# Extra Tensor-engine warm-up transposes, with a zeroed tile and pacing waits, in the kernel's opening phase

A Trainium2 kernel in raw Bass, reviewed for correctness before it was run.

## The reference

~~~python
import math
import jax, jax.numpy as jnp
from jax import lax
import numpy as np
D_MODEL = 2048
BATCH = 1
SEQ = 256
DEPTH = 1
CHUNK = 64
Q_BLOCK = 128
MIX_WIDTH = D_MODEL
MLA_HEADS = 8
MLA_Q_RANK = 512
MLA_KV_RANK = 256
MLA_NOPE_DIM = 128
MLA_ROPE_DIM = 64
MLA_V_DIM = 128
FOX_HEADS = 8
FOX_HEAD_DIM = 128
D_FF = 5632
MACARON_WEIGHT = 0.5
ROPE_THETA = 10000.0
EPS = 1e-6
N_MOD = 9
FOX_WIDTH = FOX_HEADS * FOX_HEAD_DIM
IN_SIZES = (MLA_Q_RANK, MLA_KV_RANK, MLA_ROPE_DIM, FOX_WIDTH, FOX_WIDTH, FOX_WIDTH, FOX_HEADS)
IN_WIDTH = sum(IN_SIZES)
IN_OFFSETS = tuple(int(v) for v in np.cumsum(IN_SIZES)[:-1])
kernel_name = "hybrid_mla_fox_macaron_adaln_block"
def rmsnorm(x, g):
    xf = x.astype(jnp.float32)
    xf = xf * lax.rsqrt(jnp.mean(xf * xf, axis=-1, keepdims=True) + EPS)
    return xf.astype(x.dtype) * g
def modulate(h, shift, scale):
    return h * (1 + scale[:, None, :]) + shift[:, None, :]
def swiglu(h, w_gate, w_up, w_down):
    return (jax.nn.silu(h @ w_gate) * (h @ w_up)) @ w_down
def rotary(x, pos):
    half = x.shape[-1] // 2
    inv = ROPE_THETA ** (-jnp.arange(half, dtype=jnp.float32) / half)
    ang = pos.astype(jnp.float32)[:, None] * inv[None, :]
    cos = jnp.cos(ang)[None, :, None, :].astype(x.dtype)
    sin = jnp.sin(ang)[None, :, None, :].astype(x.dtype)
    x1, x2 = x[..., :half], x[..., half:]
    return jnp.concatenate([x1 * cos - x2 * sin, x1 * sin + x2 * cos], axis=-1)
def blocked_attention(q, k, v, scale, logit_fn):
    S = q.shape[1]
    outs = []
    for i in range(S // Q_BLOCK):
        q0 = i * Q_BLOCK
        kv_len = q0 + Q_BLOCK
        s = jnp.einsum('bqhd,bkhd->bhqk', q[:, q0:kv_len], k[:, :kv_len]).astype(jnp.float32) * scale
        p = jax.nn.softmax(logit_fn(s, q0, kv_len), axis=-1)
        outs.append(jnp.einsum('bhqk,bkhd->bqhd', p.astype(v.dtype), v[:, :kv_len]))
    return jnp.concatenate(outs, axis=1)
def chunk_causal_logits(s, q0, kv_len):
    t = q0 + jnp.arange(Q_BLOCK)
    src = jnp.arange(kv_len)
    mask = (src[None, :] // CHUNK) <= (t[:, None] // CHUNK)
    return jnp.where(mask[None, None], s, -jnp.inf)
def hybrid_mixer(h, pos, w_in, b_forget, g_q_a, w_uq, g_kv_a, w_ukv, w_o):
    B, S, _ = h.shape
    proj = h @ w_in
    q_a, kv_a, k_pe, fq, fk, fv, f_logit = jnp.split(proj, IN_OFFSETS, axis=-1)
    q = (rmsnorm(q_a, g_q_a) @ w_uq).reshape(B, S, MLA_HEADS, MLA_NOPE_DIM + MLA_ROPE_DIM)
    kv = (rmsnorm(kv_a, g_kv_a) @ w_ukv).reshape(B, S, MLA_HEADS, MLA_NOPE_DIM + MLA_V_DIM)
    k_nope, v_mla = kv[..., :MLA_NOPE_DIM], kv[..., MLA_NOPE_DIM:]
    q_mla = jnp.concatenate([q[..., :MLA_NOPE_DIM], rotary(q[..., MLA_NOPE_DIM:], pos)], axis=-1)
    k_rope = rotary(k_pe[:, :, None, :], pos)
    k_mla = jnp.concatenate(
        [k_nope, jnp.broadcast_to(k_rope, (B, S, MLA_HEADS, MLA_ROPE_DIM))], axis=-1)
    o_mla = blocked_attention(q_mla, k_mla, v_mla,
                              1.0 / math.sqrt(MLA_NOPE_DIM + MLA_ROPE_DIM), chunk_causal_logits)
    log_f = jax.nn.log_sigmoid((f_logit + b_forget).astype(jnp.float32))
    cum = jnp.cumsum(log_f, axis=1).transpose(0, 2, 1)
    def fox_logits(s, q0, kv_len):
        bias = cum[:, :, q0:kv_len, None] - cum[:, :, None, :kv_len]
        t = q0 + jnp.arange(Q_BLOCK)
        mask = jnp.arange(kv_len)[None, :] <= t[:, None]
        return jnp.where(mask[None, None], s + bias, -jnp.inf)
    o_fox = blocked_attention(fq.reshape(B, S, FOX_HEADS, FOX_HEAD_DIM),
                              fk.reshape(B, S, FOX_HEADS, FOX_HEAD_DIM),
                              fv.reshape(B, S, FOX_HEADS, FOX_HEAD_DIM),
                              1.0 / math.sqrt(FOX_HEAD_DIM), fox_logits)
    o = jnp.concatenate([o_mla.reshape(B, S, MLA_HEADS * MLA_V_DIM),
                         o_fox.reshape(B, S, FOX_WIDTH)], axis=-1)
    return o @ w_o
def setup_inputs(seed: int = 0) -> dict:
    key = jax.random.key(seed)
    ks = jax.random.split(key, 32)
    f32 = jnp.float32
    L, D = DEPTH, D_MODEL
    def w(k, shape, fan_in, mult=1.0):
        return jax.random.normal(k, shape, f32) * (mult * fan_in ** -0.5)
    def gain(k, dim):
        return 1.0 + 0.05 * jax.random.normal(k, (L, dim), f32)
    return {
        "x": jax.random.normal(ks[0], (BATCH, SEQ, D), f32),
        "c": jax.random.normal(ks[1], (BATCH, D), f32),
        "w_ada": w(ks[2], (L, D, N_MOD * D), D, 0.5),
        "b_ada": 0.02 * jax.random.normal(ks[3], (L, N_MOD * D), f32),
        "g_ffn1_pre": gain(ks[4], D),
        "g_ffn1_post": gain(ks[5], D),
        "w1_gate": w(ks[6], (L, D, D_FF), D),
        "w1_up": w(ks[7], (L, D, D_FF), D),
        "w1_down": w(ks[8], (L, D_FF, D), D_FF),
        "g_mix_pre": gain(ks[9], D),
        "g_mix_post": gain(ks[10], D),
        "w_in": w(ks[11], (L, D, IN_WIDTH), D),
        "b_forget": jax.random.uniform(ks[12], (L, FOX_HEADS), f32, 1.0, 4.0),
        "g_q_a": gain(ks[13], MLA_Q_RANK),
        "w_uq": w(ks[14], (L, MLA_Q_RANK, MLA_HEADS * (MLA_NOPE_DIM + MLA_ROPE_DIM)), MLA_Q_RANK),
        "g_kv_a": gain(ks[15], MLA_KV_RANK),
        "w_ukv": w(ks[16], (L, MLA_KV_RANK, MLA_HEADS * (MLA_NOPE_DIM + MLA_V_DIM)), MLA_KV_RANK),
        "w_o": w(ks[17], (L, MIX_WIDTH, D), MIX_WIDTH),
        "g_ffn2_pre": gain(ks[18], D),
        "g_ffn2_post": gain(ks[19], D),
        "w2_gate": w(ks[20], (L, D, D_FF), D),
        "w2_up": w(ks[21], (L, D, D_FF), D),
        "w2_down": w(ks[22], (L, D_FF, D), D_FF),
    }
def reference(x, c, w_ada, b_ada, g_ffn1_pre, g_ffn1_post, w1_gate, w1_up, w1_down,
              g_mix_pre, g_mix_post, w_in, b_forget, g_q_a, w_uq, g_kv_a, w_ukv, w_o,
              g_ffn2_pre, g_ffn2_post, w2_gate, w2_up, w2_down):
    pos = jnp.arange(x.shape[1])
    cond = jax.nn.silu(c)
    for l in range(DEPTH):
        mod = cond @ w_ada[l] + b_ada[l]
        sh1, sc1, gt1, sh2, sc2, gt2, sh3, sc3, gt3 = jnp.split(mod, N_MOD, axis=-1)
        h = modulate(rmsnorm(x, g_ffn1_pre[l]), sh1, sc1)
        y = rmsnorm(swiglu(h, w1_gate[l], w1_up[l], w1_down[l]), g_ffn1_post[l])
        x = x + MACARON_WEIGHT * gt1[:, None, :] * y
        h = modulate(rmsnorm(x, g_mix_pre[l]), sh2, sc2)
        y = hybrid_mixer(h, pos, w_in[l], b_forget[l], g_q_a[l], w_uq[l], g_kv_a[l], w_ukv[l], w_o[l])
        x = x + gt2[:, None, :] * rmsnorm(y, g_mix_post[l])
        h = modulate(rmsnorm(x, g_ffn2_pre[l]), sh3, sc3)
        y = rmsnorm(swiglu(h, w2_gate[l], w2_up[l], w2_down[l]), g_ffn2_post[l])
        x = x + MACARON_WEIGHT * gt3[:, None, :] * y
    return x
_drawn_inputs = setup_inputs
def setup_inputs(seed=0):
    import zlib
    import numpy as np
    out = dict(_drawn_inputs(seed))
    spreads = {}
    factors = {'g_ffn1_pre': 5.306,
     'g_ffn1_post': 6.992,
     'g_mix_pre': 3.447,
     'g_mix_post': 3.882,
     'g_q_a': 8.0,
     'g_kv_a': 6.447,
     'g_ffn2_pre': 5.647,
     'g_ffn2_post': 8.0}
    for name, (base, spread) in spreads.items():
        noise = np.random.default_rng([zlib.crc32(name.encode()), seed]).standard_normal(out[name].shape)
        drawn = base * np.exp(spread * noise) if base else spread * noise
        out[name] = __import__('jax').numpy.asarray(drawn.astype(out[name].dtype))
    for name, factor in factors.items():
        out[name] = (out[name] * factor).astype(out[name].dtype)
    return out
~~~

## The kernel before

This version passed the check below.

Parts that the change does not touch are left out, as marked.

~~~python
from contextlib import ExitStack
import numpy as np
import concourse.bass as bass
from concourse import mybir
F32 = mybir.dt.float32
F32R = mybir.dt.float32r
BF16 = mybir.dt.bfloat16
ALU = mybir.AluOpType
ACT = mybir.ActivationFunctionType
AX_X = mybir.AxisListType.X
P = 128
SEQ = 256
TT = SEQ // P
D = 2048
KD = D // P
FF = 5632
Q_RANK, KV_RANK = 512, 256
NOPE, ROPE, DV = 128, 64, 128
HEADS = 8
CHUNK = 64
EPS = 1e-6
N_MOD = 9
IN_WIDTH = Q_RANK + KV_RANK + ROPE + 3 * HEADS * P + HEADS
NB = 512
FB = FF // NB
DB = D // NB
QK = NOPE + ROPE
MLA_SCALE = float(QK) ** -0.5
FOX_SCALE = float(P) ** -0.5
MASKED = -1e38
C_ID, C_TRI, C_ONE = 0, P, 2 * P
C_COS, C_SIN = 3 * P, 3 * P + TT * ROPE // 2
C_ALL = 3 * P + TT * ROPE
G_PRE = {"ffn1": 144, "mix": 176, "ffn2": 208}
G_POST = {"ffn1": 160, "mix": 192, "ffn2": 224}
G_QA, G_KV = 240, 244
V_ROWS = 246
RING = 8
HI_RING = 4
START_RING = 7
BY_PE = (1, 3, 7, 10, 13)
WIDE = NB // (2 * DB)
OPEN = 8
OPEN_FF = OPEN // 2
GROUPS = [(8, 12, 0), (12, 20, 4), (20, 24, 0), (24, 32, 4), (32, 36, 0)]
WOVEN = "WW" + 8 * "AW" + "AAW" + 36 * "AW" + "AAW"
# ... lines 47 to 112 left out
def build(nc, A, const, out):
    pl, tp, taken, order = make_plan()
    ctx = ExitStack()
    with ctx:
        def sb(name, shape, dt=F32):
            return ctx.enter_context(nc.sbuf_tensor(name, shape, dt))
        def sem(name):
            return ctx.enter_context(nc.semaphore(name))
# ... lines 121 to 127 left out
        with nc.sbuf_tensor("raw", [P, RING, 2, NB], F32) as raw:
# ... lines 129 to 138 left out
        with ExitStack() as mix:
            def mx(name, shape, dt=F32):
                return mix.enter_context(nc.sbuf_tensor(name, shape, dt))
# ... lines 142 to 158 left out
        with ExitStack() as start:
            start_acc = start.enter_context(nc.sbuf_tensor("start_acc", [P, 2, 2, NB], F32))
            start.enter_context(nc.sbuf_tensor("start_gap", [P, 8 * chunk], F32))
            part = [start.enter_context(nc.sbuf_tensor("part0", [P, OPEN_FF, TT, NB], F32))]
            start_raw = start.enter_context(nc.sbuf_tensor("start_raw", [P, START_RING, 2, NB], F32))
            part.append(start.enter_context(nc.sbuf_tensor("part1", [P, OPEN_FF, TT, NB], F32)))
        hid_hi = sb("hid_hi", [P, FF // P, SEQ], F32R)
        hid_lo = sb("hid_lo", [P, FF // P, SEQ], F32R)
        cst = sb("cst", [P, C_ALL])
        msk = sb("msk", [P, 3, P], BF16)
        gather = sb("gather", [P, DB, P])
        col = sb("col", [P, V_ROWS])
        ms = sb("ms", [P, TT])
        total = sb("total", [P, TT])
        eps = sb("eps", [P, 1])
        newton = sb("newton", [P, TT])
        warm = sb("warm", [P, 1])
        rstd = sb("rstd", [P, TT])
        forget = sb("forget", [P, KD, HEADS])
        fz = sb("fz", [P, 5, TT, HEADS])
        nbias = sb("nbias", [P, 2, TT])
        rsum = sb("rsum", [P, 2, TT])
        rinv = sb("rinv", [P, 2, TT])
        ident = cst[:, C_ID:C_ID + P]
        tri = cst[:, C_TRI:C_TRI + P]
        ones = cst[:, C_ONE:C_ONE + P]
        gate_mix = v_mla[:, :, :].rearrange("p t n -> p (t n)")
        q_rope = y[:, :, D - HEADS * ROPE:D]
        gate_ffn = y[:, 1, :]
        prob = y[:, 0, 0:4 * 3 * P].rearrange("p (n k) -> p n k", n=4)
        probT = y[:, 1, 0:2 * 3 * P].rearrange("p (n k) -> p n k", n=2)
        def score_bank(n):
            return pair[1 - n % 4 // 2][:, n % 2, :]
        pair = [ctx.enter_context(nc.psum_tensor(f"pair{i}", [P, TT, NB], F32)) for i in range(2)]
        tps = ctx.enter_context(nc.psum_tensor("tps", [P, 2, NB], F32))
        mps = ctx.enter_context(nc.psum_tensor("mps", [P, 2, NB], F32))
        raw_landed = [sem(f"raw_landed{i}") for i in range(RING)]
        small_landed = sem("small_landed")
        x_landed = sem("x_landed")
        c_landed = sem("c_landed")
        sel_landed = sem("sel_landed")
        sel_ready = sem("sel_ready")
        out_stored = sem("out_stored")
        hi_ready = sem("hi_ready")
        raw_used = sem("raw_used")
        w_used = sem("w_used")
        evac = [sem(f"evac{i}") for i in range(2)]
        t_full = sem("t_full")
        t_taken = {"v": sem("t_taken_v"), "a": sem("t_taken_a")}
        t_hi = sem("t_hi")
        h_ready = sem("h_ready")
        part_ready = sem("part_ready")
        sum_ready = sem("sum_ready")
        mod_ready = sem("mod_ready")
        gate_ready = sem("gate_ready")
        half_used = sem("half_used")
        sq_ready = sem("sq_ready")
        xsq_ready = sem("xsq_ready")
        ms_ready = sem("ms_ready")
        rstd_ready = sem("rstd_ready")
        ref_ready = sem("ref_ready")
        x_ready = sem("x_ready")
        xn_ready = sem("xn_ready")
        xn_ready_a = sem("xn_ready_a")
        cols_full = sem("cols_full")
        setup = sem("setup")
        chunk_scaled = sem("chunk_scaled")
        chunk_hi = sem("chunk_hi")
        chunk_lo = sem("chunk_lo")
        c_ready = sem("c_ready")
        gain_ready = sem("gain_ready")
        restored = sem("restored")
        turned = sem("turned")
        scaled = {"v": sem("scaled_v"), "a": sem("scaled_a")}
        start_landed = [sem(f"start_landed{i}") for i in range(START_RING)]
        start_used = sem("start_used")
        start_turned = sem("start_turned")
        start_sum = sem("start_sum")
        forget_landed = sem("forget_landed")
        forget_w_landed = sem("forget_w_landed")
        rot_ready = sem("rot_ready")
        fz_v = sem("fz_v")
        fz_a = sem("fz_a")
        cum_full = sem("cum_full")
        cum_ready = sem("cum_ready")
        score_full = sem("score_full")
        nbias_ready = sem("nbias_ready")
        exp_ready = sem("exp_ready")
        prob_ready = sem("prob_ready")
        o_full = sem("o_full")
        ohi_ready = sem("ohi_ready")
        o_ready = sem("o_ready")
        SMALL = 16 * 6
        doubled = [b.r_of(u) for b in pl["uq"] + pl["ukv"] for u in range(b.nw)]
        def landed(r, i=0, per=0):
            extra = sum(q <= r and q % RING == r % RING for q in doubled)
            return 16 * (r // RING + 1 + extra) + (i * (16 * per // RING) if per else 0)
        def plus(n, i, per):
            return n + i * per if per else n
        N_X0, N_Y1, N_X1, N_QA, N_KV, N_YM, N_XM, N_Y2 = 0, 1, 3, 4, 5, 6, 8, 9
        SQ = {N_Y1: 0, N_QA: 8, N_KV: 10, N_YM: 12, N_Y2: 20}
        XSQ = {N_X0: 0, N_X1: 4, N_XM: 8}
        XN = {"ffn1": 0, "mix": DB, "ffn2": 2 * DB}
        HR = {"ffn1": 0, "mix": 8, "qa": 16, "kv": 18, "ffn2": 19}
        TH = {}
        n_th = 0
        for k, n in (("mod1", 8), ("hid1", 2 * FB), ("modmix", 8), ("qa", 2), ("kv", 1), ("mod2", 8), ("hid2", 2 * FB)):
            TH[k] = n_th
            n_th += n
        XB = D // 2
        GATE = {"ffn1": 0, "mix": 1, "ffn2": 2}
        N_ATT = 2 * HEADS
        RUNS = {"gu1": [(b, 1) for b in range(OPEN_FF, FB)], "gu2": [(b, 1) for b in range(1, 6)] + [(6, FB - 6)]}
        def start_weight(w):
            for b in pl["pre"] + pl["gu1"]:
                if w < b.w_end:
                    return b, w - b.w
        FIRST = {"modmix": pl["win"][0], "mod2": pl["gu2"][0]}
        TURNED = {"modmix": 0, "mod2": 4}
        CHUNK0 = {"modmix": 1, "mod2": 2}
        def piece_bank(name, cp):
            if cp in (2, 3):
                return mps[:, cp - 2, :]
            if cp in (4, 5):
                return pair[(FIRST[name].g + 1) % 2][:, cp - 4, :]
            return tps[:, fill_of(name, cp) % 2, :]
        def fill_of(name, cp):
            return tp[name] + (cp if cp < 2 or name == "mod1" else cp - 4)
# ... lines 287 to 301 left out
        def _(sp):
# ... lines 303 to 342 left out
            for n in range(KD):
                load_start(n)
                if n == 4:
                    for t in range(TT):
                        sp.dma_start(x[:, t, :], A["x"][t * P:(t + 1) * P, :]).then_inc(x_landed, 16)
            for kind, n in woven(WOVEN):
                if kind == "A":
# ... lines 350 to 414 left out
        def _(act):
# ... lines 416 to 424 left out
            def square_x(k, n):
                t, c = n // 2, slice(n % 2 * XB, (n % 2 + 1) * XB)
                if k == N_X0:
                    act.wait_ge(x_landed, 16 * TT)
                else:
                    act.wait_ge(x_ready, 4 * {N_X1: 0, N_XM: 1}[k] + n + 1)
# ... lines 431 to 587 left out
            for f, gu, down in (("1", "gu1", "down1"), ("2", "gu2", "down2")):
# ... lines 589 to 684 left out
                for n in range(1, N_ATT + 6):
                    m = n - 6
                    if m >= 0:
                        act.wait_ge(o_full, m + 1)
                        nc.scalar.activation(h_hi[:, (m + HEADS) % N_ATT, :], mps[:, m % 2, 0:SEQ],
                                             ACT.Copy).then_inc(ohi_ready, 1)
                    m = n - 1
# ... lines 692 to 724 left out
        def _(dve):
# ... lines 726 to 758 left out
            def start_ada(n):
                e, j = divmod(n, KD)
                tile, total = start_raw[:, n % START_RING], start_acc[:, e % 2]
                dve.wait_ge(start_landed[n % START_RING], 16 * (n // START_RING + 1))
                if j == 0:
                    ins = nc.vector.tensor_scalar(total, tile, c_col[:, 1, 0:1], None, ALU.mult)
                else:
                    dve.drain()
                    ins = nc.vector.scalar_tensor_tensor(total, tile, c_col[:, 1, j:j + 1], total, ALU.mult, ALU.add)
                ins.then_inc(start_used, 1)
            def run(b, tasks=None, i=0, per=0, per_w=0, start=0, stop=None, n=NB, before=None):
# ... lines 770 to 781 left out
            def mod_columns(g):
                first, end, _ = GROUPS[g]
                c = slice(DB * first, DB * end)
                dve.wait_ge(sum_ready, g + 1)
                nc.vector.tensor_tensor(mod[:, c], mps[:, 0, 0:DB * (end - first)], col[:, c], ALU.add).then_inc(mod_ready, 1)
            def power(k, width, columns, t=slice(0, TT)):
                if k in XSQ:
# ... lines 789 to 857 left out
                lo(3)
                scale(4)
                weights(3)
                lo(4)
                weights(4)
                scale(6)
                lo(5)
                weights(5)
                lo(6)
                weights(6)
                lo(7)
                run(b, start=7)
            def gain_columns(v, pre):
                nc.vector.scalar_tensor_tensor(a_col[:], mod[:, (v + 1) * KD:(v + 2) * KD], 1.0,
                                               col[:, pre:pre + KD], ALU.add, ALU.mult)
                dve.drain()
                return mod[:, v * KD:(v + 1) * KD]
            def gate_columns(v, post, weight):
                nc.vector.scalar_tensor_tensor(g_col[:], mod[:, v * KD:(v + 1) * KD], weight,
                                               col[:, post:post + KD], ALU.mult, ALU.mult).then_inc(gate_ready, 1)
            def hidden(b, i=0, per_w=0, per_g=0):
                g = b.g + 1
                dve.wait_ge(evac[b.g % 2], plus(b.g // 2 + 1, i, per_g))
                dve.wait_ge(w_used, plus(b.w_end, i, per_w))
                for t in range(TT):
                    ins = nc.vector.tensor_tensor(s[:, t, :], s[:, t, :], pair[g % 2][:, t, :], ALU.mult)
                ins.then_inc(evac[g % 2], 1)
            def lo_hid(t0, th0, c0, i=0, per_t=0):
                for k in range(2):
                    dve.wait_ge(t_hi, plus(th0 + k + 1, i, per_t))
                    nc.vector.tensor_tensor(hid_lo[:, bass.ds(c0 + 2 * k, 2), :],
                                            tps[:, (t0 + k) % 2, :].rearrange("p (c t) -> p c t", c=2),
                                            hid_hi[:, bass.ds(c0 + 2 * k, 2), :],
                                            ALU.subtract).then_inc(t_taken["v"], 1)
            def evac_y(b, k, blk, gate, gate_fill, tiles=range(TT)):
                dve.wait_ge(t_taken["a"], taken[gate_fill][1])
                c = slice(blk * NB, (blk + 1) * NB)
                for t in tiles:
                    dve.wait_ge(sq_ready, SQ[k] + 2 * blk + t + 1)
                    ins = nc.vector.tensor_tensor(y[:, t, c], pair[b.g % 2][:, t, :], gate[:, c], ALU.mult)
                if t == TT - 1:
                    ins.then_inc(evac[b.g % 2], 1)
            def branch_end(b, k, gate, gate_fill, following=None):
                dve.wait_ge(t_taken["a"], taken[gate_fill][1])
                last = slice((DB - 1) * NB, DB * NB)
                for t in range(TT):
                    of_t = slice(t, t + 1)
                    power(k + t, D, DB, of_t)
                    ins = nc.vector.tensor_tensor(y[:, t, last], pair[b.g % 2][:, t, :], gate[:, last], ALU.mult)
                    if t == TT - 1:
                        ins.then_inc(evac[b.g % 2], 1)
                    refine(k + t, of_t)
                    width = XB if following is not None or t == 0 else NB
                    for h in range(D // width):
                        c = slice(h * width, (h + 1) * width)
                        nc.vector.scalar_tensor_tensor(x[:, t, c], y[:, t, c], rstd[:, of_t], x[:, t, c],
                                                       ALU.mult, ALU.add).then_inc(x_ready, 1)
                    if following is not None:
                        lo_unit(following, t)
            pre = pl["pre"][0]
            nc.vector.memset(eps[:], EPS)
            nc.vector.memset(gather[:], 0.0)
            dve.drain()
            dve.wait_ge(c_ready, 1)
            def small_tiles():
                dve.wait_ge(small_landed, SMALL)
                nc.vector.tensor_copy(msk[:, 0, :], ident)
                for q in range(DB):
                    nc.vector.tensor_reduce(gather[:, q, 32 * q:32 * q + 32], ident.rearrange("p (g i) -> p i g", i=32), AX_X, ALU.add)
                nc.vector.tensor_scalar(msk[:, 1:3, :], y[:, 0, 2 * P:4 * P].rearrange("p (m q) -> p m q", m=2),
                                        -1.0, None, ALU.mult)
                dve.wait_ge(cols_full, 1)
                nc.vector.tensor_copy(col[:], mps[:, 1, 0:V_ROWS]).then_inc(setup, 1)
                dve.wait_ge(setup, 1)
            for n in range(KD):
                if n in BY_PE:
                    continue
                if n == 5:
                    small_tiles()
                if n == 9:
                    power(N_X0, D, 2)
                if n == 11:
                    refine(N_X0)
                start_ada(n)
            def quarter_columns(e):
                dve.wait_ge(start_sum, e + 1)
                k = slice(DB * e, DB * (e + 1))
                of = lambda v: v[:, 0:2 * KD].rearrange("p (v k) -> p v k", v=2)[:, :, k]
                if e == 0:
                    sums = mps[:, 0, :].rearrange("p (v k n) -> p v k n", v=2, k=DB)[:, :, :, 0]
                else:
                    sums = ada_sum[:, :].rearrange("p (v k) -> p v k", v=2)
                    for v in range(2):
                        nc.vector.tensor_reduce(ada_sum[:, v * DB:(v + 1) * DB],
                                                mps[:, v, :].rearrange("p (c k) -> p c k", c=DB), AX_X, ALU.add)
                    dve.drain()
                nc.vector.tensor_tensor(of(mod), sums, of(col), ALU.add)
                dve.drain()
                nc.vector.scalar_tensor_tensor(a_col[:, k], mod[:, KD:2 * KD][:, k], 1.0,
                                               col[:, G_PRE["ffn1"]:G_PRE["ffn1"] + KD][:, k],
                                               ALU.add, ALU.mult).then_inc(gain_ready, 1)
                dve.drain()
            quarter_columns(0)
            for kind, n in woven(WOVEN):
                if kind == "A":
                    start_ada(KD + n)
                    continue
                turn, place = divmod(n, 2 * OPEN)
                if place == 1 and turn:
                    quarter_columns(turn)
                lo_unit(pre, n)
                if place == 1 and turn:
                    lo_piece("mod1", 2 * turn, h_hi, h_lo)
                    lo_piece("mod1", 2 * turn + 1, h_hi, h_lo)
                if turn == 0 and place < 2:
                    lo_piece("mod1", place, h_hi, h_lo)
            quarter_columns(3)
            run(pl["gu1"][0], stop=1)
            lo_piece("mod1", 6, h_hi, h_lo)
            lo_piece("mod1", 7, h_hi, h_lo)
            for n, b in enumerate(pl["gu1"][:OPEN_FF]):
                run(b, {3: lambda: hidden(pl["gu1"][n - 1])} if n else None, start=0 if n else 1)
                if n:
                    lo_hid(tp["hid1"] + 2 * (n - 1), TH["hid1"] + 2 * (n - 1), 4 * (n - 1))
            for f, gu, down in (("1", "gu1", "down1"), ("2", "gu2", "down2")):
# ... lines 983 to 1065 left out
                def before_unit(n, u):
# ... lines 1067 to 1110 left out
                    if (n, u) == (6, 3):
                        dve.wait_ge(cum_full, 1)
                        whole, left = tmp[:, 0, 0:SEQ], tmp[:, 0, SEQ:2 * SEQ]
                        nc.vector.tensor_copy(whole, mps[:, 1, 0:SEQ])
                        dve.drain()
                        nc.vector.tensor_copy(cumT[:], whole)
# ... lines 1117 to 1146 left out
                for n in range(N_ATT + 6):
# ... lines 1148 to 1169 left out
                    if 0 <= m < N_ATT:
                        o = (m + HEADS) % N_ATT
                        dve.wait_ge(ohi_ready, m + 1)
                        nc.vector.tensor_tensor(h_lo[:, o, :], mps[:, m % 2, 0:SEQ], h_hi[:, o, :],
                                                ALU.subtract).then_inc(o_ready, 1)
                    if 0 <= n - N_ATT < 4:
# ... lines 1176 to 1186 left out
                branch_end(wo[-1], N_YM, gate_mix, tp["gatemix"] + DB - 1, pl["gu2"][0])
        @block.tensor
        def _(pe):
            def tile_products(b, u, t, lhs_hi, lhs_lo, k0, g, first, last, n=NB, added=False):
                w, r = b.w + u, b.r_of(u)
                for kk in range(2):
# ... lines 1193 to 1195 left out
                    wh, wl = w_hi[:, w % HI_RING, kk, 0:n], w_lo[:, r % RING, kk, 0:n]
                    nc.tensor.matmul(o, hi, wh, start=first and kk == 0, stop=False, skip_group_check=added)
                    nc.tensor.matmul(o, hi, wl, start=False, stop=False, skip_group_check=added)
                    ins = nc.tensor.matmul(o, lo, wh, start=False, stop=last and kk == 1, skip_group_check=added)
                return ins
            def unit(b, u, lhs_hi, lhs_lo, k0, g, first, last, i=0, per=0, per_w=0, n=NB, added=False):
# ... lines 1202 to 1205 left out
            def first_unit(b, name):
                w, r = b.w, b.r
                pe.wait_ge(raw_used, r + 1)
                for kk in range(2):
# ... lines 1210 to 1217 left out
                    for t in range(TT):
                        nc.tensor.matmul(o[t], hi[t], wh, start=kk == 0, stop=False)
                        nc.tensor.matmul(o[t], hi[t], wl, start=False, stop=False)
                    if kk == 0:
                        pe.wait_ge(chunk_lo, CHUNK0[name])
                    else:
                        pe.wait_ge(h_ready, HR[name[3:] if name == "modmix" else "ffn2"] + 1)
                    for t in range(TT):
                        ins = nc.tensor.matmul(o[t], lo[t], wh, start=False, stop=False)
                ins.then_inc(w_used, 1)
            def turned_unit(b, u, rhs_hi, rhs_lo, k0, g, first, last):
                w, r = b.w + u, b.r_of(u)
                pe.wait_ge(raw_used, r + 1)
                for kk in range(2):
                    hi, lo = rhs_hi[:, k0 + kk, :], rhs_lo[:, k0 + kk, :]
                    for c in range(NB // P):
                        o = pair[g % 2][:, c // 2, c % 2 * SEQ:(c % 2 + 1) * SEQ]
                        at = slice(c * P, (c + 1) * P)
                        wh, wl = w_hi[:, w % HI_RING, kk, at], w_lo[:, r % RING, kk, at]
                        nc.tensor.matmul(o, wh, hi, start=first and kk == 0 and c % 2 == 0, stop=False,
                                         skip_group_check=True)
                        nc.tensor.matmul(o, wh, lo, start=False, stop=False, skip_group_check=True)
                        ins = nc.tensor.matmul(o, wl, hi, start=False, stop=last and kk == 1, skip_group_check=True)
                ins.then_inc(w_used, 1)
            def skewed_units(b, lhs_hi, lhs_lo, chunk_of, i=0, per=0):
# ... lines 1243 to 1249 left out
                    if t == 0:
                        ins.then_inc(half_used, 1)
            def bank_free(g, i=0, per_g=0):
                if per_g or g >= 2:
                    pe.wait_ge(evac[g % 2], plus(g // 2, i, per_g))
            def fill_free(n):
                if n >= 2:
                    who, count = taken[n - 2]
                    pe.wait_ge(t_taken[who], count)
            def transposes(n, parts, free=True):
                if free:
                    fill_free(n)
                for k, src in enumerate(parts):
                    rows = src.shape[1]
                    ins = nc.tensor.transpose(tps[0:rows, n % 2, k * P:(k + 1) * P], src, ident)
                ins.then_inc(t_full, 1)
            def turn_x(n, k, cp):
                if cp % 2 == 0:
                    pe.wait_ge(xn_ready, k + 1 + cp // 2)
                    pe.wait_ge(xn_ready_a, k + 1 + cp // 2)
                transposes(n + cp, [y[:, t, c * P:(c + 1) * P] for c in (2 * cp, 2 * cp + 1) for t in range(TT)])
            def turn_ahead(name, k, u, m):
                for cp in ((0, 1, 2, 3), (4, 5), (6, 7))[u] if u < 3 else ():
                    if not 2 <= cp < 6:
                        turn_x(fill_of(name, cp) - cp, k, cp)
                        continue
                    if cp % 2 == 0:
                        pe.wait_ge(xn_ready, k + 1 + cp // 2)
                        pe.wait_ge(xn_ready_a, k + 1 + cp // 2)
                    if cp == 2:
                        pe.wait_ge(mod_ready, m)
                    if cp == 4:
                        bank_free(FIRST[name].g + 1)
                    parts = [y[:, t, c * P:(c + 1) * P] for c in (2 * cp, 2 * cp + 1) for t in range(TT)]
                    for n, src in enumerate(parts):
                        ins = nc.tensor.transpose(piece_bank(name, cp)[:, n * P:(n + 1) * P], src, ident)
                    ins.then_inc(turned, 1)
            def turn_s(n, free=True):
                for k in range(2):
                    transposes(n + k, [s[:, t, c * P:(c + 1) * P] for c in (2 * k, 2 * k + 1) for t in range(TT)], free)
            def start_tile(tile, j, first, last):
                column = ones[:, 0:1] if j is None else c_col[:, 1, j:j + 1]
                for k in range(2 * DB):
                    c = slice((k % 4) * P, (k % 4 + 1) * P)
                    ins = nc.tensor.matmul(mps[:, 0, k * WIDE:(k + 1) * WIDE], tile[:, k // 4, c],
                                           column.to_broadcast([P, WIDE]),
                                           start=first and k == 0, stop=last, skip_group_check=True)
                return ins
            def start_columns(e):
                pe.wait_ge(start_used, by_dve(KD * (e + 1)))
                if e == 0:
                    start_tile(start_acc[:, 0], None, False, True).then_inc(start_sum, 1)
                    return
                pe.wait_ge(gain_ready, e)
                for k in range(2 * DB):
                    c = slice((k % 4) * P, (k % 4 + 1) * P)
                    ins = nc.tensor.transpose(mps[:, k // 4, c], start_acc[:, e % 2, k // 4, c], ident)
                ins.then_inc(start_sum, 1)
            def start_turn(n):
                pe.wait_ge(start_landed[n % START_RING], 16 * (n // START_RING + 1))
                start_tile(start_raw[:, n % START_RING], n, n == BY_PE[0], False).then_inc(start_turned, 1)
            def keep_warm(n):
                for k in range(n):
                    nc.tensor.transpose(mps[:, 1, k % 4 * P:(k % 4 + 1) * P], ident, ident)
            def sum_columns(g):
                first, end, base = GROUPS[g]
                pe.wait_ge(part_ready, end - GROUPS[0][0])
                if g:
                    pe.wait_ge(mod_ready, g)
                rows = part_sum[:, 4 * DB * base:4 * DB * (base + end - first)].rearrange("p (k q) -> p k q", q=DB)
                for q in range(DB):
                    ins = nc.tensor.matmul(mps[:, 0, 0:DB * (end - first)], gather[:, q, :], rows[:, :, q],
                                           start=q == 0, stop=q == DB - 1)
                ins.then_inc(sum_ready, 1)
            def gate_rows(name, t0):
                pe.wait_ge(gate_ready, GATE[name] + 1)
                for j in range(DB):
                    transposes(t0 + j, [g_col[:, k:k + 1].to_broadcast([P, P]) for k in range(4 * j, 4 * j + 4)])
            def gate_up(b, i=0, per=0, per_w=0, per_g=0, ready=None, after=None, ahead=None):
                for u in range(16):
                    if ahead is not None:
                        ahead(u)
                    g = b.g + u // 8
                    if u % 8 == 0:
                        bank_free(g, i, per_g)
                    if ready is not None and u == 0:
                        first_unit(b, "mod2")
                        continue
                    if ready is not None and u < 8:
                        pe.wait_ge(h_ready, ready + u + 1)
                    unit(b, u, h_hi, h_lo, 2 * (u % 8), g, u % 8 == 0, u % 8 == 7, i, per, per_w)
                    if after is not None and u == 2:
                        after()
            pe.wait_ge(c_ready, 1)
            start_turn(1)
            start_turn(3)
            pe.wait_ge(small_landed, SMALL)
            nc.tensor.transpose(mps[:, 1, 0:P], y[:, 0, 0:P], ident)
            rest = V_ROWS - P
            nc.tensor.transpose(mps[:, 1, P:V_ROWS], y[0:rest, 0, P:2 * P], cst[0:rest, 0:rest]).then_inc(cols_full, 1)
            pe.wait_ge(setup, 1)
            start_turn(7)
            start_turn(10)
            turn_x(tp["mod1"], XN["ffn1"], 0)
            turn_x(tp["mod1"], XN["ffn1"], 1)
            start_turn(13)
            keep_warm(6)
            start_columns(0)
            keep_warm(16)
            for v in range(4 * OPEN):
                turn, at = v // OPEN, v % OPEN
                if turn == 0:
                    bank_free(v)
                else:
                    pe.wait_ge(restored, v - OPEN + 1)
                for half in range(2):
                    b, u = start_weight(2 * v + half)
                    if at == 0:
                        pe.wait_ge(h_ready, HR["ffn1"] + 2 * turn + half + 1)
                    unit(b, u, h_hi, h_lo, 4 * turn + 2 * half, v, turn == 0 and half == 0, half == 1, added=turn > 0)
                if turn < 3 and at == 1:
                    for cp in (2 * turn + 2, 2 * turn + 3):
                        turn_x(tp["mod1"], XN["ffn1"], cp)
                if turn < 3 and at == OPEN - 2:
                    start_columns(turn + 1)
                if turn == 3 and at % 2 == 0 and at:
                    pe.wait_ge(evac[1], v // 2)
                    turn_s(tp["hid1"] + at - 2)
            for f, gu, down in (("1", "gu1", "down1"), ("2", "gu2", "down2")):
                first, t0 = pl[gu][0], tp["hid" + f]
                by_v = sum(who == "v" for who, _ in taken[:t0])
                if f == "2":
                    pe.wait_ge(mod_ready, 4)
                    keep_warm(66)
                    gate_up(first, ready=HR["ffn2"], ahead=lambda u: turn_ahead("mod2", XN["ffn2"], u, 4))
                pe.wait_ge(t_taken["a"], taken[t0 - 1][1])
                for start, count in RUNS[gu]:
                    before, b, at = pl[gu][start - 1], pl[gu][start], 2 * (start - 1)
                    with pe.Fori(0, count) as i:
                        def turn_last():
                            pe.wait_ge(evac[(before.g + 1) % 2], (before.g + 1) // 2 + 1 + i)
                            pe.wait_ge(t_taken["v"], by_v + at + i * 2)
                            turn_s(t0 + at, False)
                        gate_up(b, i, len(b.seq), 16, 1, after=turn_last)
                    if start == (FB - 4 if f == "1" else 5):
                        sum_columns(0 if f == "1" else 4)
                last = pl[gu][-1]
                gate_rows("ffn" + f, tp["gate" + f])
                pe.wait_ge(evac[(last.g + 1) % 2], (last.g + 1) // 2 + 1)
                turn_s(tp["hidlast" + f])
                who, count = taken[tp["hidlast" + f] + 1]
                for n, b in enumerate(pl[down]):
                    bank_free(b.g)
                    for u in range(18 if n == DB - 1 else 22):
                        if n == 0 and u == 20:
                            pe.wait_ge(t_taken[who], count)
                        if f == "1" and n in (1, 3) and u == 6:
                            sum_columns(n // 2 + 1)
                        unit(b, u, hid_hi, hid_lo, 2 * u, b.g, u == 0, u == 21)
                    if n == DB - 1:
                        skewed_units(b, hid_hi, hid_lo, lambda u: 2 * u)
                if f == "2":
                    break
                win = pl["win"]
                pe.wait_ge(mod_ready, 3)
                keep_warm(66)
                for n, b in enumerate(win):
                    bank_free(b.g)
                    for u in range(8):
# ... lines 1419 to 1429 left out
                        if n and u == (7 if n <= 3 else 5):
# ... lines 1431 to 1443 left out
                            if n == 5:
                                pe.wait_ge(fz_v, 3)
                                nc.tensor.matmul(mps[:, 1, 0:P], lf[:, 0, :], tri, start=True, stop=True)
                                nc.tensor.matmul(mps[:, 1, P:SEQ], lf[:, 0, :], ones, start=True, stop=False)
                                nc.tensor.matmul(mps[:, 1, P:SEQ], lf[:, 1, :], tri, start=False,
                                                 stop=True).then_inc(cum_full, 1)
                uq, ukv, wo = pl["uq"], pl["ukv"], pl["wo"]
# ... lines 1451 to 1470 left out
                def scores(n):
# ... lines 1472 to 1479 left out
                    if n < HEADS:
                        for first, q, keys, o, _ in tiles:
                            nc.tensor.matmul(o, fqk[:, n, q], fqk[:, HEADS + n, keys], start=first, stop=False, skip_group_check=True)
                        for _, _, _, _, diagonal in tiles:
                            nc.tensor.matmul(diagonal, msk[:, 0, :], msk[:, 1, :], start=False, stop=False, skip_group_check=True)
                        for _, _, keys, o, _ in tiles:
                            ins = nc.tensor.matmul(o, sel_b[:, n, :], cumT[:, keys], start=False, stop=True, skip_group_check=True)
                    else:
                        h = n - HEADS
                        for first, q, keys, o, _ in tiles:
                            nc.tensor.matmul(o, qnT[:, h, q], knT[:, h, keys], start=first, stop=False, skip_group_check=True)
                            nc.tensor.matmul(o, qrT[:, h // 2, q], krT[:, h % 2, keys], start=False, stop=False, skip_group_check=True)
                        for _, _, _, _, diagonal in tiles:
                            ins = nc.tensor.matmul(diagonal, msk[:, 0, :], msk[:, 2, :], start=False, stop=True, skip_group_check=True)
                    ins.then_inc(score_full, 1)
                def outputs(m):
# ... lines 1496 to 1503 left out
                    pt = probT[:, m % 2, :]
                    o = mps[:, m % 2, :]
                    nc.tensor.matmul(o[:, 0:P], v[0], pt[:, 0:P], start=True, stop=True)
                    nc.tensor.matmul(o[:, P:SEQ], v[0], pt[:, P:2 * P], start=True, stop=False)
                    nc.tensor.matmul(o[:, P:SEQ], v[1], pt[:, 2 * P:3 * P], start=False, stop=True).then_inc(o_full, 1)
                wo = pl["wo"]
                def rows_of_wo(u):
# ... lines 1511 to 1544 left out
_NAMES = ["x", "c", "w_ada", "b_ada", "w1_gate", "w1_up", "w1_down", "w_in", "b_forget", "w_uq", "w_ukv", "w_o",
# ... lines 1546 to 1565 left out
def kernel(**inputs):
# ... lines 1567 to 1570 left out
    def given(name, a):
        a = np.ascontiguousarray(a)
        arrays[f"in_{name}"] = a
        return nc.dram_tensor(f"in_{name}", a.shape, F32, kind="ExternalInput").ap()
    A = {}
# ... lines 1576 to 1587 left out
    out = nc.dram_tensor("out", (SEQ, D), F32, kind="ExternalOutput").ap()
# ... lines 1589 to 1592 left out
~~~

## The change

The change is meant to keep the PE array busy while the first loads arrive, so that its clock is already at full rate when the real matmuls begin. The Vector engine zeroes a corner of `y` as `blank`, and the PE transposes that tile until the constants have landed, then transposes `ident`. The results go to an unused half of `mps` bank 1 and are never read. Waits on `setup` and on the arrival of `x` spread the bursts across the opening.

~~~diff
--- before.py
+++ after.py
@@ -220,9 +220,11 @@
         x_ready = sem("x_ready")
         xn_ready = sem("xn_ready")
         xn_ready_a = sem("xn_ready_a")
         cols_full = sem("cols_full")
+        blank = y[:, 1, 0:P]
         setup = sem("setup")
+        blank_ready = sem("blank_ready")
         chunk_scaled = sem("chunk_scaled")
         chunk_hi = sem("chunk_hi")
         chunk_lo = sem("chunk_lo")
         c_ready = sem("c_ready")
@@ -915,8 +917,9 @@
                     if following is not None:
                         lo_unit(following, t)
             pre = pl["pre"][0]
             nc.vector.memset(eps[:], EPS)
+            nc.vector.memset(blank, 0.0).then_inc(blank_ready, 1)
             nc.vector.memset(gather[:], 0.0)
             dve.drain()
             dve.wait_ge(c_ready, 1)
             def small_tiles():
@@ -1307,8 +1310,11 @@
                 ins.then_inc(start_sum, 1)
             def start_turn(n):
                 pe.wait_ge(start_landed[n % START_RING], 16 * (n // START_RING + 1))
                 start_tile(start_raw[:, n % START_RING], n, n == BY_PE[0], False).then_inc(start_turned, 1)
+            def warm_up(n, tile):
+                for k in range(n):
+                    nc.tensor.transpose(mps[:, 1, (2 + k % 2) * P:(3 + k % 2) * P], tile, tile)
             def keep_warm(n):
                 for k in range(n):
                     nc.tensor.transpose(mps[:, 1, k % 4 * P:(k % 4 + 1) * P], ident, ident)
             def sum_columns(g):
@@ -1339,17 +1345,26 @@
                         pe.wait_ge(h_ready, ready + u + 1)
                     unit(b, u, h_hi, h_lo, 2 * (u % 8), g, u % 8 == 0, u % 8 == 7, i, per, per_w)
                     if after is not None and u == 2:
                         after()
+            pe.wait_ge(blank_ready, 1)
+            warm_up(28, blank)
             pe.wait_ge(c_ready, 1)
             start_turn(1)
+            warm_up(8, blank)
             start_turn(3)
             pe.wait_ge(small_landed, SMALL)
             nc.tensor.transpose(mps[:, 1, 0:P], y[:, 0, 0:P], ident)
             rest = V_ROWS - P
             nc.tensor.transpose(mps[:, 1, P:V_ROWS], y[0:rest, 0, P:2 * P], cst[0:rest, 0:rest]).then_inc(cols_full, 1)
             pe.wait_ge(setup, 1)
+            warm_up(16, ident)
+            pe.wait_ge(x_landed, 16)
+            warm_up(12, ident)
+            pe.wait_ge(x_landed, 16 * TT)
+            warm_up(8, ident)
             start_turn(7)
+            warm_up(6, ident)
             start_turn(10)
             turn_x(tp["mod1"], XN["ffn1"], 0)
             turn_x(tp["mod1"], XN["ffn1"], 1)
             start_turn(13)
~~~

## The check

The check is the build for the chip, then a run in the instruction-level simulator with its race detector on. The run must end, and the outputs must be finite and agree with the reference within bounds. The ways it can end:

A. it passes
B. a data race: two accesses to the same memory (SBUF, PSUM or DRAM) that nothing orders, a PSUM bank conflict among them
C. a semaphore race: a wait that different increments can meet, or an increment or clear that is not ordered with a wait and can change what the wait sees
D. deadlock or hang: instructions wait on each other for ever, whether the build finds the cycle, the simulator stops, or the run times out
E. NaN or inf turns up in an output or on the way
F. wrong values: finite, but they differ from the reference by more than the check allows
G. a read of memory that was never written or still holds another tile's data, or an access out of bounds
H. the build refuses the kernel: no space, an operand or instruction that the hardware rules do not allow, or a check of the builder such as low-precision accumulation
I. the chip stops the program with an error

## The review, before the run

**`x_landed`.** The SP loop issues two loads back to back, `sp.dma_start(x[:, t, :], ...).then_inc(x_landed, 16)` for `t` in 0 and 1, with nothing waited for between them. Until now the visible reader was ACT's `act.wait_ge(x_landed, 16 * TT)`. That asks for 32, the sum of everything, so it has only one meaning.

The change adds `pe.wait_ge(x_landed, 16)` while both loads may be in flight. Sixteen can come from the load of `t=0`, from the load of `t=1`, or from a mixture such as 9 + 7. The Trainium skill's page "DMA: Bandwidth & Descriptors" says that a DMA's increment of 16 is made of separate completions on up to 16 engines. It adds that DMAs of one issuing engine do not complete in FIFO order, and that two in flight should not share a semaphore for intermediate counts. Issuing both from SP therefore does not order their increments.

The PE reads no byte of `x` after this wait, so no value depends on which load met it. A detector that judges the semaphore itself still sees a wait that unordered increments can meet. The rest of the kernel avoids this pattern. `raw_landed` and `start_landed` have one semaphore per ring slot, `small_landed` is waited for at its full `16 * 6`, and `t_taken` and `scaled` are split by producer. This wait deserves the least trust.

**`blank = y[:, 1, 0:P]`.** The DVE memset increments `blank_ready`, and the PE waits for 1 before its first read, so the read is initialised. The visible small tiles use `y[:, 0, ...]`, the other row.

The next writers are the normalised `x` pieces. Both blank bursts precede the transpose that increments `cols_full`, and the PE runs in order. `small_tiles` has `dve.wait_ge(cols_full, 1)` before `power(N_X0, ...)` and `refine(N_X0)`, so writes that depend on `rstd` come after the reads.

One point is not fully visible: where `square_x(N_X0)` puts its squares. If that were `y[:, t, c]`, the `t=0` half would already have collided with the small tiles in the version that passed, unless ACT first waits for `setup`. That wait would cover `blank` too. A small risk of a data race remains.

**`mps` bank 1.** `warm_up` writes columns 256 to 511, alternating two 128-column slots. The vector rows occupy columns 0 to 245. DVE reads those after `cols_full`, and the PE writes nothing more in the bank until `pe.wait_ge(setup, 1)`, which the DVE copy itself signals. No two engines touch the bank at once there. Later `keep_warm` calls use the same bank, from the same engine in order.

**Accumulation.** The open sum from `start_tile` is in bank 0. Whatever the transposes clear belongs to bank 1, so the sum across tiles 1, 3, 7, 10 and 13 survives.

**`ident`.** It is read only after `pe.wait_ge(small_landed, SMALL)`. Safe.

**Deadlock.** The `x` loads are issued after `load_start(4)`. The first seven start tiles fit in `START_RING = 7`, so this needs no progress from the PE. `setup` needs DVE tiles 0, 2 and 4, `small_landed` and `cols_full`, all reachable. `blank_ready` is incremented before DVE waits for `c_ready`. No cycle.

**Shapes and numerics.** Each transpose is 128 by 128 fp32 into 128 fp32 columns, like `keep_warm`. Zeros as both data and identity are finite, and nothing reads the result. One more semaphore stays below the 256 on the core, of which some are reserved. The arithmetic that reaches the output is unchanged.

Chances: A 14%, B 6%, C 74%, D 1%, E 1%, F 1%, G 1%, H 1%, I 1%.

Forecast: C

## The result

The version failed with a semaphore race.

~~~text
SemaphoreRace: PE (I-7617) waits for semaphore $109 x_landed >= 16, which can be met by SP (I-57) (incremented it to 16) and also by SP (I-58) (incremented it to 32): on hardware the wait may pass after either.
~~~

## The repair

A later version passed the same check. Against the failing version:

~~~diff
--- before.py
+++ after.py
@@ -1307,19 +1307,19 @@
                 for k in range(2 * DB):
                     c = slice((k % 4) * P, (k % 4 + 1) * P)
                     ins = nc.tensor.transpose(mps[:, k // 4, c], start_acc[:, e % 2, k // 4, c], ident)
                 ins.then_inc(start_sum, 1)
             def start_turn(n):
                 pe.wait_ge(start_landed[n % START_RING], 16 * (n // START_RING + 1))
                 start_tile(start_raw[:, n % START_RING], n, n == BY_PE[0], False).then_inc(start_turned, 1)
             def warm_up(n, tile):
                 for k in range(n):
-                    nc.tensor.transpose(mps[:, 1, (2 + k % 2) * P:(3 + k % 2) * P], tile, tile)
+                    nc.tensor.matmul(mps[:, 1, (2 + k % 2) * P:(3 + k % 2) * P], tile, tile, start=True, stop=True)
             def keep_warm(n):
                 for k in range(n):
                     nc.tensor.transpose(mps[:, 1, k % 4 * P:(k % 4 + 1) * P], ident, ident)
             def sum_columns(g):
                 first, end, base = GROUPS[g]
                 pe.wait_ge(part_ready, end - GROUPS[0][0])
                 if g:
                     pe.wait_ge(mod_ready, g)
                 rows = part_sum[:, 4 * DB * base:4 * DB * (base + end - first)].rearrange("p (k q) -> p k q", q=DB)
@@ -1352,19 +1352,19 @@
             start_turn(1)
             warm_up(8, blank)
             start_turn(3)
             pe.wait_ge(small_landed, SMALL)
             nc.tensor.transpose(mps[:, 1, 0:P], y[:, 0, 0:P], ident)
             rest = V_ROWS - P
             nc.tensor.transpose(mps[:, 1, P:V_ROWS], y[0:rest, 0, P:2 * P], cst[0:rest, 0:rest]).then_inc(cols_full, 1)
             pe.wait_ge(setup, 1)
             warm_up(16, ident)
-            pe.wait_ge(x_landed, 16)
+            pe.wait_ge(start_landed[4], 16)
             warm_up(12, ident)
             pe.wait_ge(x_landed, 16 * TT)
             warm_up(8, ident)
             start_turn(7)
             warm_up(6, ident)
             start_turn(10)
             turn_x(tp["mod1"], XN["ffn1"], 0)
             turn_x(tp["mod1"], XN["ffn1"], 1)
             start_turn(13)
~~~

## Which parts matter

Each of these was run through the same check:

- only the part of the repair at lines 1316 to 1316 (from `nc.tensor.transpose(mps[:, 1, (2 + k % 2) * P:(3 + k % 2) * P], tile, `) of the failing version: failed with a semaphore race, as before
- only the part of the repair at lines 1361 to 1361 (from `pe.wait_ge(x_landed, 16)`) of the failing version: passed the check

## Why

**The fault.** The SP loop issues both loads of `x` on one semaphore: `for t in range(TT): sp.dma_start(x[:, t, :], A["x"][t * P:(t + 1) * P, :]).then_inc(x_landed, 16)`. `TT` is 256 / 128 = 2, so `x_landed` can reach 32. The lines shown put no wait between the two issues. The change adds this on the PE, after `pe.wait_ge(setup, 1)`:

`pe.wait_ge(x_landed, 16)`

**How the message comes about.** In the simulated run SP's I-57 took the semaphore to 16 and I-58 took it to 32. Nothing orders the two completions. If the second load finished first, its increment would be the one that made 16. The detector names both: the wait "can be met by SP (I-57) (incremented it to 16) and also by SP (I-58) (incremented it to 32)". Issue from the same engine does not help. The Trainium skill's page "DMA: Bandwidth & Descriptors" says that completion is not FIFO per issuing engine, and that an intermediate semaphore value does not tell which bytes have landed.

The wait two lines later, `pe.wait_ge(x_landed, 16 * TT)`, asks for 32. That value needs both loads in full, so it has one meaning. ACT's identical wait for `16 * TT` was already in the version that passed. The message names only the wait for 16.

**What removes it.** The repair changes that one wait to `pe.wait_ge(start_landed[4], 16)`. Alone, this change passed the check. `start_landed` has one semaphore per ring slot. With `START_RING = 7`, slot 4 is filled by start tile 4 and next by tile 11. The DVE waits for 16 on that slot before it uses tile 4, and it signals the use with `start_used`. The wait by which SP holds back tile 11 is in lines left out. The passing run agrees that only tile 4's load can first meet 16.

**Cure or silence.** The ambiguous wait is gone, so this is a cure of the reported fault and does not merely hide it. It guarded no data in the lines shown: what follows it is `warm_up(12, ident)`, which reads only `ident` and writes scratch columns of `mps` bank 1.

As pacing, the new wait appears to do nothing. The DVE loop runs `start_ada(4)`, with its wait for 16 on `start_landed[4]`, before `small_tiles()` at `n == 5`. `setup` is incremented inside `small_tiles()`, and the PE has already waited for `setup`. By the time the PE reaches the new wait it is already met. Deleting the line should therefore pass as well (not run). To pace on the first half of `x`, each load could have its own semaphore (not run).

**What has nothing to do with it.** Replacing `nc.tensor.transpose` with `nc.tensor.matmul` in `warm_up` failed alone with the same semaphore race, and the wait alone passed without it. The run that passed still had the transposes, `blank`, its memset and `blank_ready`, so none of these fails the check.

**Not settled.** Nothing shown measures how long the PE stays busy or whether the clock warms as planned. No run shows how the partial increments of the two loads would fall on a chip.

## On a chip

The wait could pass after either load, or after a mixture of both loads' partial increments, as the DMA skill page's account of semaphores implies. By the code shown this would only move the start of `warm_up(12, ident)`, which reads no `x`, and the wait for `16 * TT` follows, so no wrong value is to be expected. It could become a stale read if the PE used the first half of `x` after that wait; neither case was run on a chip.

## The review in hindsight

The forecast was right, and the deciding step came first: "Sixteen can come from the load of `t=0`, from the load of `t=1`, or from a mixture such as 9 + 7." The review found both issuers in the SP loop, saw that no wait stands between them, and compared the new value with ACT's `16 * TT`, which has only one meaning. It also separated the question of data from that of the semaphore: no byte of `x` is read after the wait, yet the detector objects to the wait itself.

The suspicion left open, where `square_x(N_X0)` writes its squares relative to `blank`, concerned lines left out. The run that passed with only the wait changed shows that the check has no objection there.

The review counted that `setup` needs DVE tiles 0, 2 and 4, but used this only against deadlock. The same count shows that the repair's wait on `start_landed[4]` is already met after `setup`.

## What to carry to other kernels

When a change adds a wait to an existing semaphore, list every increment that can be in flight and ask whether the value waited for has only one way of being reached. The full sum of all the DMAs that can have incremented it by then does; a part of it does not while they are in flight together, even when one engine issued them all in order. A wait used only for pacing is judged like any other, so look for a semaphore that belongs to a single transfer, or to a ring slot that never has two loads in flight. Then check that an earlier wait does not already imply the new one, since such a wait paces nothing.
